# A change to a kernel

A Trainium2 kernel in raw Bass. Each change is traced through the code before it is run; then its result is given, and at the end why.

## The inputs

From the reference program:

~~~python
D_MODEL = 1024
BATCH = 1
SEQ = 256
DEPTH = 1
CHUNK = 64
Q_BLOCK = 128
SB_HEADS = 8
SB_HEAD_DIM = 64
DA_HEADS = 4
DA_HEAD_DIM = 64
SB_WIDTH = SB_HEADS * SB_HEAD_DIM
DA_WIDTH = DA_HEADS * 2 * DA_HEAD_DIM
IN_WIDTH = 3 * SB_WIDTH + 3 * DA_WIDTH
N_BRANCH = 2
ROPE_THETA = 500000.0
ROPE_DIM = DA_HEAD_DIM // 4
D_FF = ((8 * D_MODEL // 3 + 255) // 256) * 256
EPS = 1e-6
NEG_INF = -1e30
DEPTH_2 = 2
N_A = DEPTH_2 // 2
N_B = DEPTH_2 - N_A
RMS_EPS = 1e-6
FOX_HEADS = 16
FOX_HEAD_DIM = D_MODEL // FOX_HEADS
FOX_WIDTH = FOX_HEADS * FOX_HEAD_DIM
MLA_HEADS = 16
MLA_NOPE = 64
MLA_ROPE = 32
MLA_V = 64
KV_RANK = 4 * MLA_V
Q_RANK = 12 * MLA_V
ROPE_THETA_2 = 10000.0
D_FF_2 = ((8 * D_MODEL // 3 + 255) // 256) * 256
_drawn_inputs = setup_inputs
def setup_inputs(seed=0):
    out = dict(first_inputs(seed))
    for name, value in second_inputs(seed + 1).items():
        if name != "x":
            out[name + "_2"] = value
    return out
def setup_inputs(seed=0):
    import zlib
    import numpy as np
    out = dict(_drawn_inputs(seed))
    spreads = {}
    factors = {'g_q': 4.433,
     'g_k': 5.702,
     'lam_q1': 8.0,
     'lam_k2': 2.751,
     'g_sub': 4.644,
     'b_gate': 8.0,
     'g_ffn': 3.568,
     'attn_norm_2': 6.24,
     'ffn_norm_2': 3.477,
     'kv_norm_2': 8.0,
     'ckv_norm_2': 8.0,
     'cq_norm_2': 8.0,
     'final_norm_2': 2.785}
    for name, (base, spread) in spreads.items():
        noise = np.random.default_rng([zlib.crc32(name.encode()), seed]).standard_normal(out[name].shape)
        drawn = base * np.exp(spread * noise) if base else spread * noise
        out[name] = __import__('jax').numpy.asarray(drawn.astype(out[name].dtype))
    for name, factor in factors.items():
        out[name] = (out[name] * factor).astype(out[name].dtype)
    return out
~~~

## The kernel

This version passes the check below. Parts that the changes do not touch are left out, as marked.

~~~python
from contextlib import ExitStack
import numpy as np
import concourse.bass as bass
from concourse import mybir
P = 128
TOK = 256
D = 1024
NC = D // P
DFF = ((8 * D // 3 + 255) // 256) * 256
NG = DFF // 256
SLAB = 1024
SLOTS = 6
# ... lines 13 to 16 left out
NORMS = 7
# ... lines 18 to 20 left out
FOX = FFN1 + 6 * NG
FOXO = FOX + 24
FFN2 = FOXO + 8
DQ = FFN2 + 6 * NG
# ... lines 25 to 30 left out
NSLAB = FFN3 + 6 * NG
# ... lines 32 to 43 left out
C_ONES = 128
# ... lines 45 to 59 left out
def trunk(nc, xT_d, slab_d, vec_d, con_d, pos_d, out_d):
    f32, f32r, i32 = mybir.dt.float32, mybir.dt.float32r, mybir.dt.int32
    ALU, ACT = mybir.AluOpType, mybir.ActivationFunctionType
    with ExitStack() as ctx:
        def sb(name, shape, dt=f32):
            return ctx.enter_context(nc.sbuf_tensor(name, shape, dt))
        def sem(name):
            return ctx.enter_context(nc.semaphore(name))
# ... lines 68 to 70 left out
        xT = sb("xT", [P, NC, TOK])
# ... lines 72 to 77 left out
        rB = sb("rB", [P, TOK])
# ... lines 79 to 85 left out
        sumsq = sb("sumsq", [P, TOK])
# ... lines 87 to 92 left out
        bank = [ctx.enter_context(nc.psum_tensor(f"bank{i}", [P, 512], f32)) for i in range(8)]
# ... lines 94 to 108 left out
        low = chunks(arena, 9216, 4)
# ... lines 110 to 123 left out
        ones = span(con, C_ONES, P)
# ... lines 125 to 128 left out
        in_x = [sem(f"in_x{i}") for i in range(4)]
        in_vec, in_con, in_pos, out_done = (sem(n) for n in ("in_vec", "in_con", "in_pos", "out_done"))
        loaded = [sem(f"loaded{i}") for i in range(SLOTS)]
        hi_made, lo_made, slab_done = sem("hi_made"), sem("lo_made"), sem("slab_done")
        x_ready, ahi_ready, alo_ready = sem("x_ready"), sem("ahi_ready"), sem("alo_ready")
        bhi_ready, blo_ready = sem("bhi_ready"), sem("blo_ready")
        sum_done, r_ready, col_done, col_ready = sem("sum_done"), sem("r_ready"), sem("col_done"), sem("col_ready")
        qk_taken, v_taken = sem("qk_taken"), sem("v_taken")
        z_done, z_log, z_sp, z_masked, incl_done, a_exp, a_masked, sbo_done, sbo_hi, sbo_lo = (
            sem(n) for n in ("z_done", "z_log", "z_sp", "z_masked", "incl_done", "a_exp", "a_masked",
                             "sbo_done", "sbo_hi", "sbo_lo"))
        g_taken, g_scaled, g_ready, branch_taken = (sem(n) for n in ("g_taken", "g_scaled", "g_ready", "branch_taken"))
        pair_sq, pair_sum, pair_r, pair_n, rot_done, pair_ready = (
            sem(n) for n in ("pair_sq", "pair_sum", "pair_r", "pair_n", "rot_done", "pair_ready"))
        lam_ready, lamx_ready, lamc_ready = sem("lam_ready"), sem("lamx_ready"), sem("lamc_ready")
        ds_done, ds_taken, ds_exp, dp_ready, dt_done, dt_taken, do_done, do_taken, dms_done, dr_ready, \
            dn_ready, do_hi, do_lo = (
                sem(n) for n in ("ds_done", "ds_taken", "ds_exp", "dp_ready", "dt_done", "dt_taken", "do_done",
                                 "do_taken", "dms_done", "dr_ready", "dn_ready", "do_hi", "do_lo"))
        mix_ready, mhi_ready, mlo_ready = sem("mix_ready"), sem("mhi_ready"), sem("mlo_ready")
        acc_done = sem("acc_done")
        low_taken, gu_taken, gu_scaled, silu_ready, up_taken, ff_made, ffhi_ready, fflo_ready = (
            sem(n) for n in ("low_taken", "gu_taken", "gu_scaled", "silu_ready", "up_taken", "ff_made", "ffhi_ready",
                             "fflo_ready"))
        wf_ready, wfhi_ready, f_done, f_abs, f_log, f_ready, c_done, pick_ready, chi_ready, decay_ready = (
            sem(n) for n in ("wf_ready", "wfhi_ready", "f_done", "f_abs", "f_log", "f_ready", "c_done", "pick_ready",
                             "chi_ready", "decay_ready"))
        s_done, s_taken, p_exp, p_ready, t_done, t_taken, o_done, o_hi, o_lo = (
            sem(n) for n in ("s_done", "s_taken", "p_exp", "p_ready", "t_done", "t_taken", "o_done", "o_hi", "o_lo"))
        epsv_ready, latms_ready, lathi_ready, latlo_ready, latsum_done, latr_ready, latcol_done, latcol_ready = (
            sem(n) for n in ("epsv_ready", "latms_ready", "lathi_ready", "latlo_ready", "latsum_done", "latr_ready", "latcol_done",
                             "latcol_ready"))
        uq_taken, rq_ready, uk_taken, uv_taken, rope_ready, krope_ready = (
# ... lines 162 to 170 stand in the diff
            return 0.125 if g < HEADS else 96.0 ** -0.5
        def latent(i):
            if i < 6:
                return span(vec, V_CQ + i, 1), cq_hi[:, i, :], cq_lo[:, i, :]
            return span(vec, V_CKV + i - 6, 1), ckv_hi[:, i - 6, :], ckv_lo[:, i - 6, :]
        def lat_bank(i):
            return half((4, 0, 1, 2)[i % 4], 0)
        def gain(m, c):
            return span(vec, V_GAIN + 8 * m + c, 1)
        def half(b, i):
            return bank[b][:, i * TOK:(i + 1) * TOK]
        def acc(n):
            return half(n // 2, n % 2)
# ... lines 184 to 188 left out
        def soft_bank(g):
            return bank[4 if g < HEADS and g % 2 else 6]
        GATE_BANK = (4, 2)
        def branch(s):
            return s % 4, s // 4
        def branch_bank(s):
            return 4 + s // 4 + 2 * (s % 2)
        def da_pair(p):
            return span(arena, (3072, 4096)[p % 2] + 2 * TOK * (p // 2), 2 * TOK)
        def kv_banks(e):
            return ((0, 1), (2, 3), (5, 6), (0, 1))[e]
        def uq_out(h):
            return half((4, 0, 1, 2)[h % 4], 0)
# ... lines 202 to 208 stand in the diff
            for n in range(SLOTS):
                sp.dma_start(stage[:, n, :], slab_d[n]).then_inc(loaded[n], 16)
                if n == 0:
                    sp.dma_start(vec[:, :], vec_d).then_inc(in_vec, 16)
                    for i in range(4):
                        sp.dma_start(xT[:, 2 * i:2 * i + 2, :], xT_d[:, 2 * i:2 * i + 2, :]).then_inc(in_x[i], 16)
                if n == 4:
                    sp.dma_start(con[:, :], con_d).then_inc(in_con, 16)
                    sp.dma_start(pos[:, :], pos_d).then_inc(in_pos, 16)
            def load(n, at):
                sp.wait_ge(lo_made, n + 1 - SLOTS)
                sp.dma_start(stage[:, n % SLOTS, :], slab_d[at]).then_inc(loaded[n % SLOTS], 16)
            def ffn_loads(base):
                for n in range(base, base + 5):
                    load(n, n)
                with sp.Fori(0, NG - 1) as i:
                    for c, shift in enumerate((1, 1, -2, 0, 0, 0)):
                        n = base + 5 + c
                        sp.wait_ge(lo_made, i * SLOTS + (n + 1 - SLOTS))
                        sp.dma_start(stage[:, n % SLOTS, :],
                                     slab_d[bass.ds(i * SLOTS + (n + shift), 1)].rearrange("a p n -> p (a n)")
                                     ).then_inc(loaded[n % SLOTS], 16)
                load(base + 6 * NG - 1, base + 6 * NG - 1)
            for n in range(SLOTS, FFN1):
                load(n, n)
            ffn_loads(FFN1)
            for n in range(FOX, FOXO):
                load(n, n + {1: 1, 2: -1}.get((n - FOX) % 6, 0))
            for n in range(FOXO, FFN2):
                load(n, n)
            ffn_loads(FFN2)
# ... lines 240 to 252 stand in the diff
                return nc.tensor.matmul(out, lhsT, rhs, start=start, stop=True, skip_group_check=True)
            def by_weights(slot, col, out, x_hi, x_lo, start):
                hi, lo = w_hi[:, slot, col:col + P], w_lo[:, slot, col:col + P]
                mm(out, hi, x_hi, start)
                mm(out, hi, x_lo, False)
                return mm(out, lo, x_hi, False)
            def by_tokens(hi, lo, out, x_hi, x_lo, start):
                mm(out, x_hi, hi, start)
                mm(out, x_lo, hi, False)
                return mm(out, x_hi, lo, False)
            def first_column_slabs(n, outs, m):
                pe.wait_ge(lo_made, n + len(outs))
                def product(i, k, low):
                    slot, w = (n + i) % SLOTS, slice(k * P, k * P + P)
                    if low:
# ... lines 268 to 281 left out
            def column_slab(n, slot, out, hi=a_hi, lo=a_lo, kv=False):
                pe.wait_ge(lo_made, n + 1)
                for k in range(NC):
                    if kv:
                        pe.wait_ge(blo_ready, k + 1)
                    last = by_weights(slot, k * P, out, hi[:, k, :], lo[:, k, :], k == 0)
                last.then_inc(slab_done, 1)
            def row_slab(n, slot, x_hi, x_lo, first, free={}):
                pe.wait_ge(lo_made, n + 1)
                for c in range(NC):
                    if c in free:
                        pe.wait_ge(*free[c])
                    last = by_weights(slot, c * P, acc(c), x_hi, x_lo, first and c % 2 == 0)
# ... lines 295 to 301 stand in the diff
                pe.wait_ge(*lo_ready[0])
                pe.wait_ge(lo_made, n + 1)
                for c in range(head):
                    by_weights(s0, c * P, acc(c), *xs[0], False)
                pe.wait_ge(*hi_ready[1])
                pe.wait_ge(lo_made, n + 2)
                for c in range(head):
                    mm(acc(c), w_hi[:, s1, c * P:c * P + P], x_hi, False)
                    mm(acc(c), w_lo[:, s1, c * P:c * P + P], x_hi, False)
                pe.wait_ge(*lo_ready[1])
                for c in range(head):
                    ended(c, mm(acc(c), w_hi[:, s1, c * P:c * P + P], x_lo, False))
                for c in range(head, NC):
                    for j, slot in enumerate((s0, s1)):
                        last = by_weights(slot, c * P, acc(c), *xs[j], False)
# ... lines 317 to 319 left out
            def norm_sum(m):
                pe.wait_ge(in_con, 16)
                pe.wait_ge(sq_added, add_index(m) + 7)
                mm(half(7, 0), ones, sumsq[:, :], True).then_inc(sum_done, 1)
# ... lines 324 to 418 left out
            def da_out_sum(h):
                pe.wait_ge(do_taken, h + 1)
                mm(half(1, 0), ones, sq[:, 0:TOK], True).then_inc(dms_done, 1)
            TILES = ((slice(0, 128), slice(0, P), slice(0, P)), (slice(128, 384), slice(P, TOK), slice(0, TOK)))
            def fox_scores(k):
# ... lines 424 to 431 left out
                for out, of_q, of_k in TILES:
                    for b, g, r in heads:
                        r = slice(r.start, r.start + 48)
                        last = mm(b[:, out], pick[r, g:g + 1].to_broadcast([48, P]), decay[r, of_k], False)
# ... lines 436 to 488 left out
            def ffn_round(f, base, i, last=False):
                n, q = base - 1 + 6 * i, 22 * f + 2 * i
                slot = [(base - 1 + c) % SLOTS for c in range(6)]
                for p in range(2):
                    pe.wait_ge(gu_taken, q + p - 1)
                    wide_slab(n + 3 * p, slot[3 * p], bank[4 + 2 * p])
                    pe.wait_ge(ff_made, q + p - 1)
# ... lines 496 to 508 left out
            def ffn(f, base):
                q = 22 * f
                if f:
                    pe.wait_ge(ff_made, q)
# ... lines 513 to 515 left out
                pe.wait_ge(r_ready, 2 * f + 2)
# ... lines 517 to 519 left out
                with pe.Fori(1, NG - 1) as i:
                    ffn_round(f, base, i)
                ffn_round(f, base, NG - 1, last=True)
# ... lines 523 to 530 left out
            for J in range(2):
                for c in range(6):
# ... lines 533 to 536 left out
                    if n == 4:
                        norm_cols(rB, r_ready, 1, bank[7][:, 256:258], col_done)
# ... lines 539 to 576 left out
            for J in range(4, 8):
                for c in range(6):
# ... lines 579 to 582 left out
                    if n == FOX + 2:
                        norm_cols(rB, r_ready, 3, bank[7][:, 256:258], col_done)
# ... lines 585 to 605 left out
            for i in range(9):
# ... lines 607 to 617 left out
                if i == 6:
                    pe.wait_ge(sq_added, add_index(5) - 1)
                    pe.wait_ge(epsv_ready, 1)
                    mm(half(7, 0), ones, sumsq[:, :], True).then_inc(latsum_done, 1)
            pe.wait_ge(latlo_ready, 8)
            for e in range(4):
                m, banks = UK + e, kv_banks(e)
                pe.wait_ge(lo_made, m + 1)
                if e == 2:
                    pe.wait_ge(ff_made, 22 * 2)
# ... lines 628 to 639 left out
                if e == 0:
                    pe.wait_ge(sq_added, add_index(5))
                    pe.wait_ge(latr_ready, 1)
                    mm(half(7, 0), ones, sumsq[:, :], True).then_inc(latsum_done, 1)
# ... lines 644 to 649 left out
                pe.wait_ge(lo_made, n + 1)
                for j in range(8):
                    h, b = divmod(8 * s + j, 6)
                    if b == 0 and h == 1:
                        pe.wait_ge(uv_taken, 2)
                    if b == 0 and h == 3:
                        pe.wait_ge(uk_taken, 2)
                    if b == 0 and h >= 4:
                        pe.wait_ge(uq_taken, h - 3)
                    last = by_weights(n % SLOTS, j * P, uq_out(h), cq_hi[:, b, :], cq_lo[:, b, :],
                                      b == 0)
                last.then_inc(slab_done, 1)
                attend(n)
# ... lines 663 to 674 stand in the diff
            def chain(ins):
                steps[0] += 1
                ins.then_inc(act_step, 1)
                act.wait_ge(act_step, steps[0])
            def split_hi(n, slot, turn):
                act.wait_ge(loaded[slot], 16 * (turn + 1))
                nc.scalar.activation(w_hi[:, slot, :], stage[:, slot, :], ACT.Copy).then_inc(hi_made, 1)
            def next_hi(n):
                if n + SLOTS < NSLAB:
                    act.wait_ge(slab_done, n + 1)
                    split_hi(n + SLOTS, n % SLOTS, n // SLOTS + 1)
            def inverse_rms(out, sums, count):
                chain(nc.scalar.activation(out, sums, ACT.Ln, scale=1.0 / count, bias=eps[0:out.shape[0], :]))
                return nc.scalar.activation(out, out, ACT.Exp, scale=-0.5)
            def inverse_root(t):
                chain(nc.scalar.activation(t, t, ACT.Ln))
                return nc.scalar.activation(t, t, ACT.Exp, scale=-0.5)
            def log1p_exp(t, sign=1.0):
                chain(nc.scalar.activation(t, t, ACT.Exp, scale=sign))
                return nc.scalar.activation(t, t, ACT.Ln, bias=1.0)
            def square(x, index):
                if index >= 2:
                    act.wait_ge(sq_added, index - 1)
                nc.scalar.activation(sq[:, (index % 2) * TOK:(index % 2 + 1) * TOK], x, ACT.Square
                                     ).then_inc(sq_made, 1)
            def squares(m, chunks_):
                for c in chunks_:
                    if c == 0:
                        nc.scalar.activation(sumsq[:, :], xT[:, c, :], ACT.Square).then_inc(sq_first, 1)
                    else:
                        square(xT[:, c, :], add_index(m) + c - 1)
            def norm_start(m):
                for c in range(NC):
                    act.wait_ge(x_ready, 8 * (m - 1) + c + 1)
                    nc.scalar.activation(a_hi[:, c, :], xT[:, c, :], ACT.Copy, scale=gain(m, c)
                                         ).then_inc(ahi_ready, 1)
                    squares(m, (c,))
            def norm_end(m):
                act.wait_ge(sum_done, m + 1)
                inverse_rms(rB[:, :], half(7, 0), D).then_inc(r_ready, 1)
            def v_out(J, v, n):
# ... lines 716 to 718 left out
                for t in range(2):
                    last = nc.scalar.activation(v[:, t, j * TOK:(j + 1) * TOK], half(V_BANK, t), ACT.Copy,
                                                scale=r_col[:, t:t + 1])
                last.then_inc(v_taken, 1)
            def latent_split(i):
# ... lines 724 to 727 left out
                if i in (0, 6):
                    nc.scalar.activation(sumsq[:, :], raw, ACT.Square).then_inc(sq_first, 1)
                else:
                    square(raw, add_index(5) - 6 + (i - 1 if i < 6 else 5))
                nc.scalar.activation(hi, raw, ACT.Copy, scale=g).then_inc(lathi_ready, 1)
# ... lines 733 to 742 left out
            def sb_out(c):
                act.wait_ge(sbo_done, 2 * c + 2)
                nc.scalar.activation(oa_hi[:, c, :], half(5, 0), ACT.Copy).then_inc(sbo_hi, 1)
            def da_exp(h):
                act.wait_ge(ds_taken, h + 1)
                for e in range(2):
                    for t, cols in enumerate((slice(0, 128), slice(128, 384))):
                        i = 2 * e + t
                        last = nc.scalar.activation(soft_p[:, e, cols], soft_s[:, e, cols], ACT.Exp, scale=0.125,
                                                    bias=s_neg[:, i:i + 1], accum_out=s_sum[:, i:i + 1])
                last.then_inc(ds_exp, 1)
            def da_turned(h):
                act.wait_ge(dt_done, h + 1)
                nc.scalar.activation(soft_t[:, h % 2, :], bank[0][:, 0:384], ACT.Copy).then_inc(dt_taken, 1)
            def da_squares(h):
                act.wait_ge(do_done, h + 1)
                nc.scalar.activation(o_raw[:, h % 2, :], half(5, 0), ACT.Copy)
                nc.scalar.activation(sq[:, 0:TOK], half(5, 0), ACT.Square).then_inc(do_taken, 1)
# ... lines 761 to 763 left out
            def da_out(h):
                act.wait_ge(dn_ready, h + 1)
                nc.scalar.activation(ob_hi[:, h, :], tmp[:, 5, :], ACT.Copy).then_inc(do_hi, 1)
            def exps(g):
                act.wait_ge(s_taken, g + 1)
                for t, cols in enumerate((slice(0, 128), slice(128, 384))):
                    i = 2 * (g % 2) + t
                    last = nc.scalar.activation(soft_p[:, g % 2, cols], soft_s[:, g % 2, cols], ACT.Exp,
                                                scale=soft_scale(g), bias=s_neg[:, i:i + 1],
                                                accum_out=s_sum[:, i:i + 1])
                last.then_inc(p_exp, 1)
            def turned(g):
                act.wait_ge(t_done, g + 1)
                nc.scalar.activation(soft_t[:, g % 2, :], bank[7][:, 0:384], ACT.Copy).then_inc(t_taken, 1)
            def out_hi(k):
                act.wait_ge(o_done, 2 * k + 2)
                nc.scalar.activation((fo_hi if k < 8 else mo_hi)[:, k % 8, :], half(5, 0), ACT.Copy).then_inc(o_hi, 1)
# ... lines 781 to 808 left out
            def ff_high(q, p):
                act.wait_ge(ff_made, q + 1)
                nc.scalar.activation(ff_hi[:, p, :], tmp[:, 4 + p, :], ACT.Copy).then_inc(ffhi_ready, 1)
            def low_out(n, i):
                act.wait_ge(slab_done, n + 1)
                nc.scalar.activation(low[:, i, :], half(4 + (0, 2, 1, 3)[i], 1), ACT.Copy).then_inc(low_taken, 1)
            def ffn_first(f, base):
                q = 22 * f
                for c in range(5):
                    n = base + c
                    if c == 1:
                        norm_end(2 * f + 1)
# ... lines 821 to 836 left out
            def ffn_round(f, base, i, last=False):
                for c in range(5 if last else 6):
# ... lines 839 to 849 left out
                    if not last or n + SLOTS < NSLAB:
                        act.wait_ge(slab_done, n + 1)
                        split_hi(n + SLOTS, slot, i + (base - 1 + c) // SLOTS + 1)
            def ffn(f, base):
                ffn_first(f, base)
                with act.Fori(1, NG - 1) as i:
                    ffn_round(f, base, i)
                ffn_round(f, base, NG - 1, last=True)
                nc.scalar.preload_act_table_set("natural_log_exp_and_others")
            def after_rows(base, m):
                norm_start(m)
# ... lines 861 to 865 left out
            for c in range(NC):
                if c % 2 == 0:
                    act.wait_ge(in_x[c // 2], 16)
                nc.scalar.activation(a_hi[:, c, :], xT[:, c, :], ACT.Copy, scale=gain(0, c)).then_inc(ahi_ready, 1)
# ... lines 870 to 872 left out
            nc.scalar.activation(wf_hi, wf, ACT.Copy).then_inc(wfhi_ready, 1)
            for n in range(DA):
                if n == 0:
                    act.wait_ge(in_con, 16)
                    norm_end(0)
# ... lines 878 to 888 left out
            def gates_out(c):
# ... lines 890 to 892 left out
                nc.scalar.activation(x, x, ACT.Exp, scale=-1.0).then_inc(g_ready, 2)
            for c in range(16):
# ... lines 895 to 901 left out
                if c < 4:
                    act.wait_ge(qk_taken, 12 if c < 2 else 16)
                    nc.scalar.activation(sq[:, :], da_pair(c), ACT.Square).then_inc(pair_sq, 1)
# ... lines 905 to 909 left out
            for s in range(8):
# ... lines 911 to 913 left out
                if side:
                    act.wait_ge(mix_ready, j + 1)
                    nc.scalar.activation(b_hi[:, 2 * j:2 * j + 2, :], gates[:, 2 * j:2 * j + 2, :], ACT.Copy
# ... lines 917 to 920 left out
            after_ffn = [FFN1 + 6 * NG - 2, FFN2 + 6 * NG - 2]
            norm_start(2)
            next_hi(after_ffn[0])
            next_hi(after_ffn[0] + 1)
            for n in range(FOX, FOXO):
                if n == FOX + 1:
                    norm_end(2)
# ... lines 928 to 933 left out
                if n == FOX + 5:
                    act.wait_ge(c_done, 1)
                    act.wait_ge(pick_ready, 4)
                    for r in (0, 64):
                        last = nc.scalar.activation(decay[r:r + 16, :], bank[7][r:r + 16, 256:512], ACT.Copy)
# ... lines 939 to 943 left out
            norm_start(4)
            next_hi(after_ffn[1])
            next_hi(after_ffn[1] + 1)
            for i in range(9):
                n = DQ + i
                if i < 4:
                    for c in (2 * i, 2 * i + 1):
                        nc.scalar.activation(b_hi[:, c, :], xT[:, c, :], ACT.Copy, scale=gain(7, c)
                                             ).then_inc(bhi_ready, 1)
                if i == 1:
                    norm_end(4)
# ... lines 955 to 962 left out
            def rope_keys():
                act.wait_ge(rope_ready, 1)
                for r in (64, 96):
                    nc.scalar.dma_start(mla_k[r:r + 32, :, :],
                                        k_rope[64:96, :].unsqueeze(1).to_broadcast([32, HEADS, TOK])
                                        ).then_inc(krope_ready, 16)
            for e in range(4):
# ... lines 970 to 972 left out
                if e >= 2:
                    act.wait_ge(slab_done, UK + e + 1)
                    act.wait_ge(latcol_ready, 1)
                    for t in range(2):
                        last = nc.scalar.activation(mla_v[:, t, 512 * (e - 2):512 * (e - 1)],
                                                    bank[kv_banks(e)[t]][:, :], ACT.Copy, scale=r_col[:, t:t + 1])
                    last.then_inc(uv_taken, 1)
                next_hi(UK + e)
                if e == 1:
                    rope_keys()
            for s in range(12):
                next_hi(UQ + s)
                attend(UQ + s)
            rows_out(MLAO)
            after_rows(MLAO, 5)
# ... lines 988 to 998 stand in the diff
            def chain(ins):
                steps[0] += 1
                ins.then_inc(dve_step, 1)
                dve.wait_ge(dve_step, steps[0])
            def times(out, a, b):
                return nc.vector.tensor_tensor(out, a, b, ALU.mult)
            def minus_abs(out, x):
                return nc.vector.scalar_tensor_tensor(out, x, -1.0, x, ALU.mult, ALU.min)
            def minus_hi(out, a, hi):
                return nc.vector.tensor_tensor(out, a, hi.bitcast(f32), ALU.subtract)
            def split_lo(n, slot):
                dve.wait_ge(hi_made, n + 1)
                minus_hi(w_lo[:, slot, :], stage[:, slot, :], w_hi[:, slot, :]).then_inc(lo_made, 1)
            def next_lo(n):
                if n + SLOTS - LAG < NSLAB:
                    split_lo(n + SLOTS - LAG, (n - LAG) % SLOTS)
# ... lines 1015 to 1036 stand in the diff
            def qk_out(J, c, n):
                q, k = ((sb_q, sb_k), (da_q, da_k), (fox_q, fox_k), (fox_q, fox_k))[J // 2]
                of, i = divmod(c, 2) if J < 4 else (c % 2, c // 2)
                chunk = 2 * (J % 2 if J < 4 else J - 4) + i
                src = qk_half(J, c)
                dve.wait_ge(slab_done, n + 1)
                dve.wait_ge(r_ready, 1 if J < 4 else 3)
                if c < 2 and J < 2:
                    nc.vector.scalar_tensor_tensor(q[:, chunk, :], src, 0.125, rB[:, :], ALU.mult, ALU.mult
                                                   ).then_inc(qk_taken, 1)
                else:
                    times((q, k)[of][:, chunk, :], src, rB[:, :]).then_inc(qk_taken, 1)
            def sb_softplus(c):
                for e in range(2):
                    dve.wait_ge(z_log, 2 * c + e + 1)
                    nc.vector.scalar_tensor_tensor(soft_p[:, e, :], bank[6 + e][:, 0:384], 0.0,
                                                   soft_s[:, e, :], ALU.max, ALU.add).then_inc(z_sp, 1)
# ... lines 1054 to 1056 left out
            def masked_max(i, b, mask, s, cols):
                return nc.vector.tensor_tensor_reduce(
                    out=s[:, cols], in0=b[:, cols], in1=con[:, mask + cols.start:mask + cols.stop], scale=1.0,
                    scalar=-3.0e38, op0=ALU.add, op1=ALU.max, accum_out=s_max[:, i:i + 1])
            TILES = (slice(0, 128), slice(128, 384))
            def da_max(h):
# ... lines 1063 to 1069 left out
                nc.vector.tensor_scalar(s_neg[:, 0:4], s_max[:, 0:4], -0.125, None, ALU.mult).then_inc(ds_taken, 1)
            def da_probs(h):
                dve.wait_ge(ds_exp, h + 1)
                chain(nc.vector.reciprocal(s_inv[:, 0:4], s_sum[:, 0:4]))
                nc.vector.tensor_scalar(s_inv[:, 4:6], s_inv[:, 2:4], neg_lam, None, ALU.mult)
                for t, cols in enumerate(TILES):
                    last = nc.vector.tensor_scalar(soft_p[:, 0, cols], soft_p[:, 0, cols], s_inv[:, t:t + 1], None,
                                                   ALU.mult)
                chain(last)
                for t, cols in enumerate(TILES):
                    last = nc.vector.scalar_tensor_tensor(soft_p[:, 0, cols], soft_p[:, 1, cols],
                                                          s_inv[:, 4 + t:5 + t], soft_p[:, 0, cols], ALU.mult,
                                                          ALU.add)
                last.then_inc(dp_ready, 1)
            def da_out(h):
# ... lines 1085 to 1087 left out
                nc.vector.scalar_tensor_tensor(tmp[:, 5, :], o_raw[:, h % 2, :], g_sub, tmp[:, 4, :], ALU.mult, ALU.mult
# ... lines 1089 to 1092 left out
            def maxima(g):
# ... lines 1094 to 1100 left out
                nc.vector.tensor_scalar(s_neg[:, i:i + 2], s_max[:, i:i + 2], -soft_scale(g), None, ALU.mult
                                        ).then_inc(s_taken, 1)
            def probs(g):
# ... lines 1104 to 1106 left out
                for t, cols in enumerate(TILES):
                    last = nc.vector.tensor_scalar(soft_p[:, g % 2, cols], soft_p[:, g % 2, cols],
                                                   s_inv[:, i + t:i + t + 1], None, ALU.mult)
# ... lines 1110 to 1136 left out
            def rows_out(base):
                for n in range(base, base + NC + 2):
                    attend_first(n)
                    if n < base + NC - 2:
                        next_lo(n)
                    attend(n)
            def after_rows(base, m):
                norm_start(m, base + NC - 1)
                next_lo(base + NC - 2)
                next_lo(base + NC - 1)
            def both_halves(out, b, i, count):
                dve.wait_ge(low_taken, count)
                return nc.vector.tensor_tensor(out, half(b, 0), low[:, i, :], ALU.add)
            def gate(q, p, lows):
                both_halves(tmp[:, p, :], 4 + 2 * p, p, lows + 1).then_inc(gu_taken, 1)
                dve.wait_ge(gu_taken, q + 1)
                times(tmp[:, p, :], tmp[:, p, :], rB[:, :]).then_inc(gu_scaled, 1)
            def plain_gate(n, q):
                dve.wait_ge(slab_done, n + 1)
                times(tmp[:, 0, :], half(4, 0), rB[:, :]).then_inc(gu_taken, 1)
            def silu_out(q, p):
                dve.wait_ge(silu_ready, q + 1)
                times(tmp[:, p, :], tmp[:, 2 + p, :], rB[:, :]).then_inc(silu_scaled, 1)
            def up(q, p, lows, ups):
# ... lines 1161 to 1163 left out
                times(tmp[:, 4 + p, :], tmp[:, 4 + p, :], tmp[:, p, :]).then_inc(ff_made, 1)
            def plain_up(n, q, p):
                dve.wait_ge(slab_done, n + 1)
                dve.wait_ge(silu_scaled, q + 1)
                nc.vector.tensor_tensor(tmp[:, 4 + p, :], half(5 + 2 * p, 0), tmp[:, p, :], ALU.mult
                                        ).then_inc(ff_made, 1)
# ... lines 1170 to 1172 left out
            def ffn_first(f, base):
                split_lo(base + 4, (base + 4) % SLOTS)
                split_lo(base + 5, (base + 5) % SLOTS)
                dve.wait_ge(r_ready, 2 * f + 2)
# ... lines 1177 to 1181 left out
                next_lo(base + 2)
                gate(q + 1, 1, lows)
                next_lo(base + 3)
                silu_out(q + 1, 1)
                up(q + 1, 1, lows, 20 * f)
                next_lo(base + 4)
                ff_low(q + 1, 1)
            def ffn_round(f, base, i, last=False):
                def round_lo(c):
                    n = base - 1 + 6 * i + c
                    if not last or n + SLOTS - LAG < NSLAB:
# ... lines 1193 to 1196 left out
                    round_lo(3 * p)
                    silu_out(q, p)
                    if last and p:
                        plain_up(base + 63, q, 1)
                        ff_low(q, p)
                        round_lo(4)
                        return
                    round_lo(3 * p + 1)
                    up(q, p, lows, q - 2 * f - 1)
                    round_lo(3 * p + 2)
                    ff_low(q, p)
            def ffn(f, base):
                ffn_first(f, base)
# ... lines 1210 to 1218 stand in the diff
            for n in range(1, SLOTS - LAG):
                split_lo(n, n)
            for e in range(2):
                q, k = (span(vec, V_LAM + 128 * e + 64 * i, 64) for i in range(2))
                last = nc.vector.tensor_tensor_reduce(out=forget[:, 0:64] if e else tmp[:, 0, 0:64], in0=q, in1=k, scale=1.0,
                                                      scalar=0.0, op0=ALU.mult, op1=ALU.add,
                                                      accum_out=lam_sum[:, e:e + 1])
            last.then_inc(lam_ready, 1)
            nc.vector.tensor_scalar(g_sub, span(vec, V_GSUB, 1), 1.0 - LAMBDA_INIT, None, ALU.mult)
            for n in range(DA):
                if n == 2:
                    for c in range(4):
                        qk_out(0, c, c)
                next_lo(n)
# ... lines 1233 to 1238 left out
            for n in range(DA, GATE):
                attend_first(n)
                if n == DA:
                    dve.wait_ge(lamx_ready, 1)
                    chain(nc.vector.tensor_tensor(neg_lam, lam_exp[:, 1:2], lam_exp[:, 0:1], ALU.subtract))
                    chain(nc.vector.tensor_scalar(neg_lam, neg_lam, -LAMBDA_INIT, None, ALU.add))
                next_lo(n)
# ... lines 1246 to 1248 left out
            def normed_pair(p):
                x = da_pair(p)
                dve.wait_ge(pair_r, p + 1)
                nc.vector.scalar_tensor_tensor(x, x, span(vec, V_GQ + p % 2, 1),
                                               tmp[:, 4:6, :].rearrange("p c t -> p (c t)"), ALU.mult, ALU.mult
                                               ).then_inc(pair_n, 1)
            def rotated_pair(p):
                x, r = da_pair(p), tmp[:, 0:2, :]
                dve.wait_ge(rot_done, p + 1)
                for i in range(2):
                    t = slice(i * TOK, (i + 1) * TOK)
                    times(r[:, i, :], half(3, i), con[:, C_SIN:C_SIN + TOK])
                    last = times(x[:, t], x[:, t], con[:, C_COS:C_COS + TOK])
                chain(last)
                nc.vector.tensor_tensor(x, x, r.rearrange("p c t -> p (c t)"), ALU.add).then_inc(pair_ready, 1)
            for c in range(16):
                n = GATE + c
                attend_first(n)
                next_lo(n)
# ... lines 1268 to 1272 left out
                times(gates[:, c, :], half(GATE_BANK[c % 2], 0), rB[:, :]).then_inc(g_taken, 1)
                dve.wait_ge(g_taken, c + 1)
                nc.vector.tensor_scalar(gates[:, c, :], gates[:, c, :], span(vec, V_BGATE + c, 1), -87.0, ALU.add,
# ... lines 1276 to 1281 left out
            for s in range(8):
                n, (j, side) = BRANCH + s, branch(s)
                attend_first(n)
                next_lo(n)
# ... lines 1286 to 1290 left out
                times(gated, bank[branch_bank(s)][:, :].rearrange("p (c t) -> p c t", t=TOK), gated
                      ).then_inc(branch_taken, 1)
                if side:
                    dve.wait_ge(branch_taken, s + 1)
                    nc.vector.tensor_tensor(gates[:, 2 * j:2 * j + 2, :], gates[:, 2 * j:2 * j + 2, :], gated, ALU.add
# ... lines 1296 to 1302 left out
            chain(nc.vector.tensor_scalar(ang, arg, con[r, C_COLS + 1:C_COLS + 2], None, ALU.mult))
            chain(nc.vector.tensor_scalar(turns, ang, 0.15915494309189535, 12582912.0, ALU.mult, ALU.add))
            chain(nc.vector.tensor_scalar(turns, turns, -12582912.0, None, ALU.add))
            for part in TWO_PI:
                chain(nc.vector.scalar_tensor_tensor(ang, turns, -part, ang, ALU.mult, ALU.add))
            chain(nc.vector.tensor_scalar(arg, ang, 3.1415925, -3.1415925, ALU.min, ALU.max))
            chain(minus_abs(arg[0:32, :], ang[0:32, :]))
            nc.vector.tensor_scalar(arg[0:32, :], arg[0:32, :], 1.5707964, None, ALU.add).then_inc(trig_arg, 1)
# ... lines 1311 to 1313 left out
            for n in range(FOX, FOXO):
                attend_first(n)
                J, c = 4 + (n - FOX) // 6, (n - FOX) % 6
                if n == FOX + 1:
                    dve.wait_ge(trig_ready, 1)
                    nc.vector.tensor_scalar(trig[r, :], trig[r, :], con[r, C_COLS + 2:C_COLS + 3], None, ALU.mult
# ... lines 1320 to 1324 left out
                next_lo(n)
                if n >= FOX + 2 and c < 4:
                    qk_out(J, c, n)
                if n == FOX + 4:
                    dve.wait_ge(f_done, 1)
                    dve.wait_ge(col_ready, 2)
                    for part in range(2):
                        for t in range(2):
                            out = forget[:, 16 * t:16 * t + 16]
                            last = nc.vector.scalar_tensor_tensor(
                                out, bank[7][:, 32 * t + 16 * part:32 * t + 16 * part + 16], r_col[:, t:t + 1],
                                out if part else span(vec, V_BF, 16), ALU.mult, ALU.add)
# ... lines 1337 to 1350 left out
            def key_value_low(c):
                dve.wait_ge(bhi_ready, c + 1)
                scaled_lo(b_lo[:, c, :], xT[:, c, :], gain(7, c), b_hi[:, c, :]).then_inc(blo_ready, 1)
            def mean_square(out, count):
                nc.vector.scalar_tensor_tensor(out, half(7, 0), 1.0 / count, eps_v, ALU.mult, ALU.add
                                               ).then_inc(latms_ready, 1)
            for i in range(9):
                n = DQ + i
                next_lo(n)
                for c in {1: (0, 1), 2: (2, 3), 3: (4,), 4: (5,), 5: (6, 7)}.get(i, ()):
                    key_value_low(c)
                if i == 2:
                    dve.wait_ge(sum_done, 5)
                    nc.vector.tensor_scalar(eps_v, half(7, 0), EPS / D, EPS * EPS, ALU.mult, ALU.add
# ... lines 1365 to 1373 left out
                if i == 8:
                    b = lat_bank(8)
                    dve.wait_ge(slab_done, n + 1)
                    dve.wait_ge(r_ready, 5)
                    times(k_rope[64:96, :], b[64:96, :], trig[64:96, :])
                    chain(times(tmp[64:96, 0, :], b[96:128, :], trig[96:128, :]))
                    chain(nc.vector.tensor_tensor(k_rope[64:96, :], k_rope[64:96, :], tmp[64:96, 0, :], ALU.add))
                    times(k_rope[64:96, :], k_rope[64:96, :], rB[64:96, :]).then_inc(rope_ready, 1)
                    dve.wait_ge(latr_ready, 1)
                    dve.wait_ge(trig_signed, 1)
                    times(rQ[64:128, :], rQ[64:128, :], trig[64:128, :]).then_inc(rq_ready, 1)
                    dve.wait_ge(rq_ready, 1)
            for e in range(4):
                next_lo(UK + e)
# ... lines 1388 to 1391 left out
                if e in (1, 2):
                    dve.wait_ge(slab_done, UK + e)
                    for c in (0, 2):
                        src = bank[kv_banks(e - 1)[c // 2]]
                        for a in (0, 64):
                            h = 8 * (e - 1) + 2 * c + a // 64
                            last = times(mla_k[0:64, h:h + 3:2, :],
                                         src[a:a + 64, :].rearrange("p (c t) -> p c t", t=TOK),
                                         rKV[a:a + 64, :].unsqueeze(1).to_broadcast([64, 2, TOK]))
# ... lines 1401 to 1404 left out
            for s in range(12):
                n = UQ + s
                attend_first(n)
                if s < 11:
                    next_lo(n)
                dve.wait_ge(slab_done, n + 1)
                for h in range(8 * s // 6, 8 * (s + 1) // 6):
                    if h == HEADS - 1:
                        dve.wait_ge(krope_ready, 32)
                    times(mla_q[:, h, :], uq_out(h), rQ[:, :]).then_inc(uq_taken, 1)
                if s == 11:
                    next_lo(n)
                attend(n)
# ... lines 1418 to 1429 stand in the diff
                t = t.rearrange("p (b t) -> p b t", b=3)[:, 0:3:2, :]
                return nc.gpsimd.affine_select(out=t, in_=t, compare_op=ALU.is_gt, fill=0.0, base=0,
                                               pattern=[[0, 2], [1, P]], channel_multiplier=-1)
            def add_squares(start, count, first):
                pool.wait_ge(sq_first, first)
                for i in range(start, start + count):
                    pool.wait_ge(sq_made, i + 1)
                    if i:
                        pool.wait_ge(sq_added, i)
                    nc.gpsimd.tensor_tensor(sumsq[:, :], sumsq[:, :], sq[:, (i % 2) * TOK:(i % 2 + 1) * TOK],
                                            ALU.add).then_inc(sq_added, 1)
            add_squares(0, 7, 1)
            for c in range(4):
# ... lines 1443 to 1445 left out
                for e in range(2):
                    pool.wait_ge(a_exp, 2 * c + e + 1)
                    below(soft_t[:, e, :]).then_inc(a_masked, 1)
            for m in range(1, 5):
                add_squares(add_index(m), 7, m + 1)
                if m == 1:
                    pool.wait_ge(slab_done, WOUT + NC)
                    nc.gpsimd.memset(decay[:, :].bitcast(f32), 0.0)
                    nc.gpsimd.memset(pick[:, :].bitcast(f32), 0.0).then_inc(pick_clear, 1)
                    pool.wait_ge(pick_clear, 1)
                    for a in range(0, P, 32):
                        nc.gpsimd.tensor_copy(pick[a:a + 16, :], ident[a:a + 16, a:a + 16]).then_inc(pick_ready, 1)
                        pool.wait_ge(pick_ready, a // 32 + 1)
# ... lines 1459 to 1468 stand in the diff
    con[:, C_ID:C_ID + P] = p == f
    con[:, C_ONES:C_ONES + P] = 1
    con[:, C_PAIR:C_PAIR + P] = p // 64 == f // 64
    half = ROPE_DIM // 2
    for m in range(P):
        if m % 64 < half:
            con[m + half, C_ROT + m] = -1
        elif m % 64 < ROPE_DIM:
            con[m - half, C_ROT + m] = 1
    con[:, C_TRI:C_TRI + P] = -1.0 * (p >= f)
    con[:, C_NEG:C_NEG + P] = -1
    con[:, C_TRIF:C_TRIF + P] = -8.0 * (p <= f)
    con[:, C_TRIF + P:C_TRIF + TOK] = -8
# ... lines 1482 to 1496 left out
def _slabs(a):
# ... lines 1498 to 1507 left out
    def ffn(gate, up, down):
        for i in range(NG):
# ... lines 1510 to 1568 left out
~~~

## The check

Each version is built for the chip and then run in the instruction-level simulator with its race detector on. The run must end, and the outputs must be finite and agree with the reference within bounds. A version can fail by a data race, a semaphore race, a deadlock, NaN or inf, wrong values, a read of memory that it has not written, or a refusal by the build. The simulator fills memory that was never written with NaN and refuses most reads of bytes that still belong to an earlier tile.

## Change 1, to the kernel above

~~~diff
--- before.py
+++ after.py
@@ -162,9 +162,10 @@
             sem(n) for n in ("uq_taken", "rq_ready", "uk_taken", "uv_taken", "rope_ready", "krope_ready"))
         fin_made = sem("fin_made")
         trig_arg, trig_ready = sem("trig_arg"), sem("trig_ready")
-        out_ready, pout_ready, fin_squared = sem("out_ready"), sem("pout_ready"), sem("fin_squared")
+        out_ready, fin_squared = sem("out_ready"), sem("fin_squared")
         sq_made, sq_added, sq_first = sem("sq_made"), sem("sq_added"), sem("sq_first")
         silu_scaled, trig_signed = sem("silu_scaled"), sem("trig_signed")
+        fin_added = sem("fin_added")
         pick_clear = sem("pick_clear")
         dve_step, act_step = sem("dve_step"), sem("act_step")
         def soft_scale(g):
@@ -202,7 +203,6 @@
         def add_index(m):
             return 7 * m + (6 if m > 4 else 0)
         outT, gained, squared = chunks(arena, 0, 8), chunks(arena, 2048, 8), chunks(arena, 4096, 8)
-        POOL_CHUNKS = (5, 7)
         block = ctx.enter_context(nc.Block())
         @block.sync
         def _(sp):
@@ -240,13 +240,12 @@
             for n in range(FFN2 + 6 * NG, FFN3):
                 load(n, n)
             ffn_loads(FFN3)
-            for c in range(NC):
-                if c in POOL_CHUNKS:
-                    sp.wait_ge(pout_ready, POOL_CHUNKS.index(c) + 1)
-                else:
-                    sp.wait_ge(out_ready, c + 1 - sum(p < c for p in POOL_CHUNKS))
-                sp.dma_start(out_d[:, c, :], outT[:, c, :]).then_inc(out_done, 16)
-            sp.wait_ge(out_done, 16 * NC)
+            for c in (0, 2, 4):
+                sp.wait_ge(out_ready, c // 2 + 1)
+                sp.dma_start(out_d[:, c:c + 2, :], outT[:, c:c + 2, :]).then_inc(out_done, 16)
+            sp.wait_ge(out_ready, 4)
+            sp.dma_start(out_d[:, 6, :], outT[:, 6, :]).then_inc(out_done, 16)
+            sp.wait_ge(out_done, 16 * 5)
         @block.tensor
         def _(pe):
             def mm(out, lhsT, rhs, start):
@@ -295,7 +294,7 @@
                 last.then_inc(slab_done, 1)
             def last_rows(n, xs, hi_ready, lo_ready, head=4):
                 def ended(c, last):
-                    if c in (1, 3, 5):
+                    if c in (1, 3, 5, 6):
                         last.then_inc(acc_done, 1)
                 s0, s1 = n % SLOTS, (n + 1) % SLOTS
                 x_hi, x_lo = xs[1]
@@ -663,12 +662,13 @@
             rows_out(MLAO, lambda c: (mo_hi[:, c, :], mo_lo[:, c, :]), lambda c: (o_hi, 8 + c + 1),
                      lambda c: (o_lo, 8 + c + 1), free={0: (uq_taken, 14), 2: (uq_taken, 15), 4: (uq_taken, 16)})
             ffn(2, FFN3)
-            for c in range(NC):
-                pe.wait_ge(fin_squared, c + 1)
-                if c == 0:
-                    pe.wait_ge(ff_made, 22 * 3)
-                last = mm(half(7, 0), ones, squared[:, c, :], c == 0)
-            last.then_inc(sum_done, 1)
+            pe.wait_ge(ff_made, 22 * 3)
+            pe.wait_ge(fin_squared, NC - 1)
+            mm(half(7, 0), ones, squared[:, NC - 2, :], True)
+            pe.wait_ge(fin_added, 5)
+            mm(half(7, 0), ones, sumsq[:, :], False)
+            pe.wait_ge(fin_squared, NC)
+            mm(half(7, 0), ones, squared[:, NC - 1, :], False).then_inc(sum_done, 1)
         @block.scalar
         def _(act):
             steps = [0]
@@ -988,11 +988,15 @@
             ffn(2, FFN3)
             for c in range(NC):
                 act.wait_ge(x_ready, 8 * 5 + c + 1)
-                nc.scalar.activation(squared[:, c, :], xT[:, c, :], ACT.Square).then_inc(fin_squared, 1)
-            for c in range(NC):
-                nc.scalar.activation(gained[:, c, :], xT[:, c, :], ACT.Copy, scale=gain(6, c)).then_inc(fin_made, 1)
-                if c == 1:
-                    norm_end(6)
+                nc.scalar.activation(squared[:, c, :] if c else sumsq[:, :], xT[:, c, :], ACT.Square
+                                     ).then_inc(fin_squared, 1)
+                if c == 3:
+                    for i in range(2):
+                        nc.scalar.activation(gained[:, i, :], xT[:, i, :], ACT.Copy, scale=gain(6, i)
+                                             ).then_inc(fin_made, 1)
+            norm_end(6)
+            act.wait_ge(out_ready, 4)
+            nc.scalar.dma_start(out_d[:, NC - 1, :], outT[:, NC - 1, :]).then_inc(out_done, 16)
         @block.vector
         def _(dve):
             steps = [0]
@@ -1015,22 +1019,23 @@
             def scaled_lo(out, x, g, hi):
                 return nc.vector.scalar_tensor_tensor(out, x, g, hi.bitcast(f32), ALU.mult, ALU.subtract)
             def acc_ready(m, c, last_slab):
-                if c < NC - 2:
-                    dve.wait_ge(acc_done, 3 * (m - 1) + c // 2 + 1)
+                if c < NC - 1:
+                    dve.wait_ge(acc_done, 4 * (m - 1) + (4 if c == 6 else c // 2 + 1))
                 else:
                     dve.wait_ge(slab_done, last_slab + 1)
+            def residual(m, c, last_slab):
+                acc_ready(m, c, last_slab)
+                nc.vector.tensor_tensor(xT[:, c, :], xT[:, c, :], acc(c), ALU.add).then_inc(x_ready, 1)
             def norm_start(m, last_slab):
                 def low(c):
                     dve.wait_ge(ahi_ready, 8 * m + c + 1)
                     scaled_lo(a_lo[:, c, :], xT[:, c, :], gain(m, c), a_hi[:, c, :]).then_inc(alo_ready, 1)
                 for c in range(NC):
                     if m:
-                        acc_ready(m, c, last_slab)
-                        nc.vector.tensor_tensor(xT[:, c, :], xT[:, c, :], acc(c), ALU.add).then_inc(x_ready, 1)
-                    if c and m < NORMS - 1:
+                        residual(m, c, last_slab)
+                    if c:
                         low(c - 1)
-                if m < NORMS - 1:
-                    low(NC - 1)
+                low(NC - 1)
             def column(m, count):
                 dve.wait_ge(col_done, count)
                 nc.vector.tensor_copy(r_col[:, :], bank[7][:, 256:258]).then_inc(col_ready, 1)
@@ -1210,9 +1215,10 @@
                 with dve.Fori(1, NG - 1) as i:
                     ffn_round(f, base, i)
                 ffn_round(f, base, NG - 1, last=True)
-                norm_start(2 * f + 2, base + 6 * NG - 1)
-                next_lo(base + 6 * NG - 2)
-                next_lo(base + 6 * NG - 1)
+                if f < 2:
+                    norm_start(2 * f + 2, base + 6 * NG - 1)
+                    next_lo(base + 6 * NG - 2)
+                    next_lo(base + 6 * NG - 1)
             split_lo(0, 0)
             dve.wait_ge(in_vec, 16)
             norm_start(0, None)
@@ -1418,12 +1424,26 @@
             rows_out(MLAO)
             after_rows(MLAO, 5)
             ffn(2, FFN3)
+            def add_square(c):
+                dve.wait_ge(fin_squared, c + 1)
+                if c > 1:
+                    dve.wait_ge(fin_added, c - 1)
+                nc.vector.tensor_tensor(sumsq[:, :], sumsq[:, :], squared[:, c, :], ALU.add).then_inc(fin_added, 1)
+            for c in range(NC):
+                residual(6, c, NSLAB - 1)
+                if c == 5:
+                    for i in (1, 2, 3):
+                        add_square(i)
+                if c == 6:
+                    add_square(4)
+            add_square(5)
+            for c in range(2, NC):
+                nc.vector.tensor_scalar(gained[:, c, :], xT[:, c, :], gain(6, c), None, ALU.mult).then_inc(fin_made, 1)
+            dve.wait_ge(fin_made, NC)
             dve.wait_ge(r_ready, 7)
-            for c in range(NC):
-                if c in POOL_CHUNKS:
-                    continue
-                dve.wait_ge(fin_made, c + 1)
-                times(outT[:, c, :], gained[:, c, :], rB[:, :]).then_inc(out_ready, 1)
+            for c in range(0, NC, 2):
+                times(outT[:, c:c + 2, :], gained[:, c:c + 2, :], rB[:, :].unsqueeze(1).to_broadcast([P, 2, TOK])
+                      ).then_inc(out_ready, 1)
         @block.gpsimd
         def _(pool):
             def below(t):
@@ -1459,10 +1479,6 @@
             add_squares(add_index(5) - 6, 5, 6)
             add_squares(add_index(5) - 1, 1, 7)
             add_squares(add_index(5), 7, 8)
-            pool.wait_ge(r_ready, 7)
-            for c in POOL_CHUNKS:
-                pool.wait_ge(fin_made, c + 1)
-                nc.gpsimd.tensor_tensor(outT[:, c, :], gained[:, c, :], rB[:, :], ALU.mult).then_inc(pout_ready, 1)
 def _constants():
     con = np.zeros((P, C_END), np.float32)
     p, f = np.arange(P)[:, None], np.arange(P)[None, :]
~~~

### Trace

1. The hunks, in order.
   - Semaphores: `pout_ready` goes, `fin_added` comes; `POOL_CHUNKS` goes.
   - SP: three two-chunk stores and one single store, with a final wait of `16 * 5` on `out_done`.
   - PE `ended`: `acc_done` is also raised at c = 6.
   - PE final sum: three matmuls into `half(7, 0)`, reading `squared[6]`, `sumsq`, `squared[7]`.
   - ACT: the square of chunk 0 goes to `sumsq`; only `gained` 0 and 1 are made here; ACT issues the store of chunk 7.
   - DVE `acc_ready`: four counts per norm, with chunk 6 on `acc_done`; `residual` is split out; `norm_start` loses its m = 6 branch; `ffn` skips it for f = 2.
   - DVE tail: residuals, `add_square`, `gained` 2..7, paired `outT` products.
   - Pool: the two output products go.

2. Output counts. DVE raises `out_ready` for c = 0, 2, 4, 6, giving 1..4. SP waits for 1, 2, 3 before pairs (0,1), (2,3), (4,5), then for 4 before chunk 6. ACT waits for 4 before chunk 7. The stores number 3 + 1 + 1 = 5, so `out_done` reaches 80, and the wait for 80 needs every one of them. SP and ACT both raise that semaphore, but only the full sum is awaited. This closes.

3. Does the final sum count every square once? `sumsq` starts as the square of chunk 0, and `add_square` runs for 1, 2, 3, 4, 5, so `fin_added` reaches 5. PE adds `squared[6]` with start True after `fin_squared` 7, `sumsq` after `fin_added` 5, and `squared[7]` after `fin_squared` 8. That is eight chunks. The last matmul raises `sum_done` to 7, which `norm_end(6)` awaits. `ff_made` 66 precedes the first write of bank 7, so the last `plain_up` read is finished. The old `sumsq` reader is the norm 5 matmul, behind `sum_done` 6, which ACT awaited in `norm_end(5)`. Values and order are sound here.

4. Can the tail stall? DVE does residuals 0..5, raising `x_ready` to 46, then `add_square(1..3)` needs `fin_squared` up to 4. ACT reaches that from `x_ready` 44. After residual 6, `add_square(4)` needs `fin_squared` 5; after residual 7, `add_square(5)` needs 6. ACT makes `gained` 0 and 1 after c = 3 with no wait on DVE. `fin_made` is 2 from ACT plus 6 from DVE, and the wait for 8 needs both. The dropped `next_lo` calls for f = 2 would target slabs at or past `NSLAB`, since the base plus 6 * NG is `NSLAB`, so no split is lost. No cycle appears.

5. Operand legality. The paired product reads `gained[:, c:c+2, :]` and a broadcast of `rB` of shape [P, 2, TOK], all in SBUF. `mla_k` is already formed from the same kind of broadcast. `tensor_scalar` with a one-column gain is ordinary.

6. `acc_done` at c = 6. For m = 6 the count awaited is 4 * 5 + 4 = 24, and for c = 0 it is 21; these match four increments in each of six `last_rows` runs. What bank is involved? `acc(n)` is `half(n // 2, n % 2)`, so `acc(6)` is bank 3 columns 0..255 and `acc(7)` is bank 3 columns 256..511. In `last_rows`, `for c in range(head, NC)` finishes both slots of c = 6, raises `acc_done`, then issues c = 7's six matmuls into the same bank on all four quadrants.
   DVE, released by `acc_done` 4m, reads `acc(6)` with nothing making it wait for c = 7. The former code held chunk 6 to `slab_done`, which follows c = 7. Counts 1, 3 and 5 end complete banks; count 6 ends half of one. The Trainium skill's PSUM page states that a TensorE write and a VectorE access of one bank and quadrant collide even at disjoint columns, without arbitration. For m = 1: PE writes `acc(7)` while DVE may run residual(1, 6). DVE may arrive late, after c = 7, but no wait makes it do so. This is an unordered bank conflict, present in each of the six residual passes.

7. DVE reads of its own writes. In the tail, `tensor_scalar(gained[:, c, :], xT[:, c, :], ...)` reads what `residual` wrote on DVE. Is each write covered by a wait?
   - c = 2..5: `add_square(5)` waits for `fin_squared` 6, which ACT raises after `x_ready` 46. Covered.
   - c = 6: `add_square(5)` also waits for `fin_added` 4, raised by `add_square(4)`, issued after residual(6) on the in-order engine. Covered.
   - c = 7: residual(7) raises `x_ready` 48 and is issued after `add_square(4)`. The only later waits before the read are `fin_squared` 6 and `fin_added` 4, both met by earlier work. `fin_made` 8 comes after the read. Not covered.

8. Does queue order close the c = 7 case? The Trainium skill's VectorE page says the drain does not make a same-engine read after write safe, though one intervening op removed the stale read when measured. Here six instructions stand between, so the data would probably be right. In semaphore terms the pair is still unordered, and the kernel elsewhere guards such pairs with `chain` or self-waits such as `dve.wait_ge(g_taken, c + 1)`.

9. Weighing. Counts, sums and stores agree, so a stall or wrong sum is not expected. Two accesses lack an ordering edge: the DVE read of `acc(6)` against PE's writes to `acc(7)` in bank 3, met first at norm 1, and the DVE read of `xT[7]` at the end. Both belong to the same class. The forecast is that the race detector stops the version, most likely on bank 3 and otherwise on `xT[7]`.

Verdict before the run: it fails with a data race (chance of passing: 12 in 100).

### Result

The version failed with a data race.

~~~text
PsumBankConflict: PSUM bank conflict (core 0): DVE READ(bank3) and the earlier PE WRITE(bank3) both use PSUM bank 3, partitions 0-31, and nothing orders them: the earlier instruction is PE instruction #1451 and engine DVE is only synchronized with PE instructions through #1445.
Prior Instruction I-2187 :  PE Matmult out=[dt.float32@bank3_set+256:[[512, 128], [1, 256]]] in=[dt.float32r@arena_r_set+5888:[[8192, 128], [1, 256]], dt.float32r@w_lo_set+1920:[[6144, 128], [1, 128]]] start_tensor_calc=False stop_tensor_calc=True tile_size=(128, 128) tile_position=(0, 0)  update:S[slab_done]++1
Current Instruction I-7752 : DVE TensorTensor wait:S[acc_done]>=4 out=[dt.float32@xT_set+1536:[[2048, 128], [1, 256]]] in=[dt.float32@xT_set+1536:[[2048, 128], [1, 256]], dt.float32@bank3_set:[[512, 128], [1, 256]]] op=AluOpType.add  update:S[x_ready]++1
~~~

## Trying a fix

Step 6 found it: DVE, released by `acc_done` >= 4, reads `acc(6)` while PE #1451 writes `acc(7)` at bank3+256, and DVE knows PE only through #1445. Chunk 6 needs `slab_done` again. Step 7's unguarded `xT[7]` read needs an `x_ready` wait for 48.

~~~diff
--- before.py
+++ after.py
@@ -295,5 +295,5 @@
             def last_rows(n, xs, hi_ready, lo_ready, head=4):
                 def ended(c, last):
-                    if c in (1, 3, 5, 6):
+                    if c in (1, 3, 5):
                         last.then_inc(acc_done, 1)
                 s0, s1 = n % SLOTS, (n + 1) % SLOTS
@@ -1020,6 +1020,6 @@
                 return nc.vector.scalar_tensor_tensor(out, x, g, hi.bitcast(f32), ALU.mult, ALU.subtract)
             def acc_ready(m, c, last_slab):
-                if c < NC - 1:
-                    dve.wait_ge(acc_done, 4 * (m - 1) + (4 if c == 6 else c // 2 + 1))
+                if c < NC - 2:
+                    dve.wait_ge(acc_done, 3 * (m - 1) + c // 2 + 1)
                 else:
                     dve.wait_ge(slab_done, last_slab + 1)
@@ -1438,4 +1438,5 @@
                     add_square(4)
             add_square(5)
+            dve.wait_ge(x_ready, 8 * 6)
             for c in range(2, NC):
                 nc.vector.tensor_scalar(gained[:, c, :], xT[:, c, :], gain(6, c), None, ALU.mult).then_inc(fin_made, 1)
~~~

Both halves of bank 3 are now read only after `slab_done`, which the last matmul of chunk 7 raises, and `acc_done` rises three times per norm on both sides. Six residual passes of eight raise `x_ready` to exactly 48, so the new wait ends. PE needs nothing from DVE between chunks 6 and 7, so no cycle arises. The remaining risk is a hidden hazard in the arena reuse or tail, judged small. Chance of passing: 88 in 100.

The patched version passed the check.

The run confirms that the patched version passes the check; it was not run on a chip. Returning chunk 6 to `slab_done` cures the bank conflict and gives up its early release, one part of the change. The count of three rises of `acc_done` and the claim that no cycle arises rest on the end of `last_rows`, lines 317 to 319, which is left out; the pass agrees with both. No run tested the `x_ready` hunk alone. That hunk also holds the products of chunks 2 to 6 until residual 7 has completed; a wait just before chunk 7's product would do.

## Why change 1 failed

The deciding rule is on the Trainium skill's PSUM page: a TensorE write and a VectorE access of one bank and quadrant collide even at disjoint columns, and reads may return wrong data. A chip would be exposed to harm whenever the two overlap.

Before the change, `if c < NC - 2` left chunk 6 to the wait on `slab_done`, so DVE could not read one half of the bank while PE still wrote the other.

The trace in hindsight. The forecast was right, and step 6 decided it. It rested on the call of `ended` for c = 6, which is left out; the count in the message fits it. Step 4's claim that no split is lost rests on `LAG`, also left out.

The second fault, steps 7 and 8, was not shown by any run: the failing run stopped at the bank conflict, and the patched version already has the wait on `x_ready`. The results leave open whether the checker would have reported it.

To carry over. When a change signals a PSUM accumulator as finished earlier, check whether later matmuls can still write any columns of the same bank, in the quadrants that are read, after the reader's wait is met.
